# A change to a kernel

A Trainium2 kernel in raw Bass. Each change is traced through the code before it is run; then its result is given, and at the end why.

## The inputs

From the reference program:

~~~python
D_MODEL = 1024
BATCH = 1
SEQ = 256
DEPTH = 1
D_MIX = D_MODEL
HG_WIDTH = D_MIX // 2
HG_DK = 128
HG_DV = 128
HG_HEADS = HG_WIDTH // HG_DV
HG_CHUNK = 64
NSA_WIDTH = D_MIX - HG_WIDTH
NSA_DH = 64
NSA_HEADS = NSA_WIDTH // NSA_DH
NSA_KV_HEADS = 2
NSA_GROUP = NSA_HEADS // NSA_KV_HEADS
CMP_LEN = 32
CMP_STRIDE = 16
SLC_LEN = 64
SLC_TOPK = 16
WIN = 512
Q_BLOCK = 128
PLE_DIM = 256
PEER_HEADS = 8
PEER_NKEYS = 128
PEER_N = PEER_NKEYS * PEER_NKEYS
PEER_DKEY = 256
PEER_TOPK = 16
PEER_TOKEN_BLOCK = 128
EPS = 1e-6
KV_WIDTH = NSA_KV_HEADS * NSA_DH
SPLIT_SIZES = (HG_WIDTH, HG_WIDTH, HG_WIDTH, HG_WIDTH, NSA_WIDTH,
               KV_WIDTH, KV_WIDTH, KV_WIDTH, KV_WIDTH, KV_WIDTH, KV_WIDTH, 3 * NSA_HEADS)
SPLIT_POINTS = tuple(int(v) for v in np.cumsum(SPLIT_SIZES)[:-1])
D_IN = int(sum(SPLIT_SIZES))
DEPTH_2 = 2
SB_HEADS = 8
SB_HEAD_DIM = 64
SB_WIDTH = SB_HEADS * SB_HEAD_DIM
RET_HEADS = 4
RET_HEAD_DIM = 128
RET_WIDTH = RET_HEADS * RET_HEAD_DIM
def setup_inputs(seed=0):
    out = dict(first_inputs(seed))
    for name, value in second_inputs(seed + 1).items():
        if name != "x":
            out[name + "_2"] = value
    return out
def setup_inputs(seed=0):
    import zlib
    import numpy as np
    out = dict(_drawn_inputs(seed))
    spreads = {}
    factors = {'hg_lb_logits': 4.315,
     'hg_out_norm': 3.004,
     'nsa_q_norm': 2.741,
     'nsa_k_norm': 2.976,
     'ple_gate_norm': 8.0,
     'sb_q_gain_2': 8.0,
     'sb_k_gain_2': 8.0,
     'ret_out_gain_2': 7.243,
     'gla_b_alpha_2': 3.708,
     'gla_out_gain_2': 7.808,
     'ffn_norm_g_2': 3.412,
     'ffn_conv_b_2': 8.0}
    for name, (base, spread) in spreads.items():
        noise = np.random.default_rng([zlib.crc32(name.encode()), seed]).standard_normal(out[name].shape)
        drawn = base * np.exp(spread * noise) if base else spread * noise
        out[name] = __import__('jax').numpy.asarray(drawn.astype(out[name].dtype))
    for name, factor in factors.items():
        out[name] = (out[name] * factor).astype(out[name].dtype)
    return out
~~~

## The kernel

This version passes the check below. Parts that the changes do not touch are left out, as marked.

~~~python
from contextlib import ExitStack
import numpy as np
import concourse.bass as bass
from concourse import mybir
F32 = mybir.dt.float32
U32 = mybir.dt.uint32
F32R = mybir.dt.float32r
I32 = mybir.dt.int32
ALU = mybir.AluOpType
ACT = mybir.ActivationFunctionType
X = mybir.AxisListType.X
P = 128
T, D = 256, 1024
TT, KD = T // P, D // P
EPS = 1e-6
# ... lines 16 to 21 stand in the diff
CMP_LEN, CMP_STRIDE = 32, 16
NCMP = (T - CMP_LEN) // CMP_STRIDE + 1
PH, NK, TOPK = 8, 128, 16
PAIRS = PH * TOPK
HPAIR = 2
UNITS = PH // HPAIR * TT
UROWS = HPAIR * TOPK
GATHER_SLOTS = 8
# ... lines 30 to 51 left out
C_COLS = {}
_at = 0
for _name, _n in (("ident", P), ("dist", TT * T), ("cbias", TT * NH * NCMP), ("cmask", TT * NCMP),
                  ("cos", TT * 64), ("sin", TT * 64), ("decay", HH * T), ("negstrict", P), ("negones", P),
# ... lines 56 to 61 left out
def shape_constants():
# ... lines 63 to 72 left out
    dc = (t[:, :, None] - cend).astype(np.float64)
# ... lines 74 to 116 left out
PLAN = bank_plan()
ROOTS = ["mix1", "nsa_qk", "hg", "kc", "nsa_o", "peer", "ple", "mix2a", "sbqk", "ret", "ffn2a", "mix2b", "gla", "ffn2b"]
# ... lines 119 to 123 left out
def two_blocks(nc, a, consts, out):
    with ExitStack() as ctx:
        def sb(name, shape, dt=F32):
            return ctx.enter_context(nc.sbuf_tensor(name, shape, dt))
        def sem(name):
            return ctx.enter_context(nc.semaphore(name))
        h = sb("h", [P, TT, D])
        hn = sb("hn", [P, TT, D])
        xT = sb("xT", [P, KD, T])
        with ExitStack() as outside_ffn:
            mixed, proj, arena, k2tok, state, wX = (outside_ffn.enter_context(nc.sbuf_tensor(*t, F32)) for t in (
# ... lines 135 to 158 left out
        std = sb("std", [P, len(ROOTS), 32])
# ... lines 160 to 175 left out
        ps = ctx.enter_context(nc.psum_tensor("ps", [P, 8, 512], F32))
        psf = ps[:].rearrange("p b n -> p (b n)")
        ident = cst[:, slice(*C_COLS["ident"])]
        def cview(name):
            return cst[:, slice(*C_COLS[name])]
        def block(i, n=1):
            return arena[:, i:i + n, :].rearrange("p a n -> p (a n)")
        def grid(ap, b, c):
            return ap.rearrange("p (b c) -> p b c", b=b, c=c)
        def tokens(lo, n, tt=None):
            v = proj[:].rearrange("p (t n) -> p t n", t=TT)
            return v[:, :, lo:lo + n] if tt is None else v[:, tt, lo:lo + n]
        def pair(turn):
            return psf[:, turn * 1024:(turn + 1) * 1024]
        gbc = block(7)
        vblock = state[0:NH * NCMP, 0, 512:1024].rearrange("p (h d) -> p h d", h=NH)
        pc = state[:, 1, 512:512 + TT * NH * NCMP].rearrange("p (t n) -> p t n", t=TT)
        pcT = state[0:NH * NCMP, 2, 512:512 + TT * P].rearrange("p (t n) -> p t n", t=TT)
        p_raw, pT = grid(proj[:, 6144:6656], TT, T), grid(proj[:, 6656:7168], 2, T)
        rows = mixed[:].rearrange("p a n -> p (a n)")
        g_rows, cw_rows, pe_rows = rows[:, 0:P], grid(rows[:, P:3 * P], 2, P), grid(rows[:, 3 * P:5 * P], 2, P)
        first_rows = rows[0:FIRST_ROWS, 5 * P:6 * P]
        w1 = wX[:].rearrange("p (k l m) -> p k l m", k=2, l=CMP_LEN)
        keys_raw, keysT = grid(wX[:, 0:2048], 16, P), grid(wX[:, 2048:4096], 16, P)
        ple = grid(wX[:, 0:2048], TT, D)
# ... lines 201 to 206 stand in the diff
        x_in = [sem(f"x_in{tt}") for tt in range(TT)]
        chunk_loaded = [sem(f"chunk_loaded{i}") for i in range(RING)]
        chunk_done = sem("chunk_done")
        pair_read = [sem("pair_read0"), sem("pair_read1")]
        cols_turned, cols_ready = sem("cols_turned"), sem("cols_ready")
        h_ready, ss_ready, var_ready, std_ready = map(sem, ("h_ready", "ss_ready", "var_ready", "std_ready"))
        src_ready, turn_done, xT_ready = map(sem, ("src_ready", "turn_done", "xT_ready"))
        dve_chain, act_chain, pool_chain = map(sem, ("dve_chain", "act_chain", "pool_chain"))
        lb_in, lb_exp = sem("lb_in"), sem("lb_exp")
        sig_ready = sem("sig_ready")
        cl_forget, cl_log, cl_diff, cl_exp, cl_ready = map(sem, ("cl_forget", "cl_log", "cl_diff", "cl_exp", "cl_ready"))
        cl_a_done, cl_a_ready, cl_k2_turned, cl_k2_ready = map(sem, (
            "cl_a_done", "cl_a_ready", "cl_k2_turned", "cl_k2_ready"))
        cl_add_done, cl_state_ready, cl_o_done, cl_o_read = map(sem, (
            "cl_add_done", "cl_state_ready", "cl_o_done", "cl_o_read"))
        qk_ready, qk_turned, qk_read = map(sem, ("qk_ready", "qk_turned", "qk_read"))
        blk_ready, hid_done, hid_ready, kvc_done, kvc_ready = map(sem, (
            "blk_ready", "hid_done", "hid_ready", "kvc_done", "kvc_ready"))
        kcd_ready, kc_turned, kcT_ready, vb_done, vb_ready = map(sem, (
            "kcd_ready", "kc_turned", "kcT_ready", "vb_done", "vb_ready"))
        cs_done, cs_shift, cs_exp, pc_ready, pc_turned, pcT_ready, oc_done = map(sem, (
            "cs_done", "cs_shift", "cs_exp", "pc_ready", "pc_turned", "pcT_ready", "oc_done"))
        s_done, s_shift, s_exp, p_turned, pT_ready, pv_done, o_read = map(sem, (
            "s_done", "s_shift", "s_exp", "p_turned", "pT_ready", "pv_done", "o_read"))
        keys_turned, keysT_ready, sk_done, sk_read, ple_turned, pleT_ready = map(sem, (
            "keys_turned", "keysT_ready", "sk_done", "sk_read", "ple_turned", "pleT_ready"))
        best_exp, idx_ready, dots_done, gelu_done, weights_ready = map(sem, (
            "best_exp", "idx_ready", "dots_done", "gelu_done", "weights_ready"))
        u_landed, v_landed = ([sem(f"{side}_landed{i}") for i in range(GATHER_SLOTS)] for side in "uv")
        u_used, v_pe_used, v_dve_used, diag_ready, slots_taken, units_taken = map(sem, (
            "u_used", "v_pe_used", "v_dve_used", "diag_ready", "slots_taken", "units_taken"))
        sb_z, sb_l, sb_sp, sb_suf, sb_t, sb_w, sb_wm, sb_o, ret_s, ret_d, ret_o = map(sem, (
# ... lines 239 to 244 stand in the diff
            src = a[name if name in a else name + "_2"]
            weights[name] = src[0].rearrange("(k p) n -> p k n", p=P)
        for layer in range(2):
            weights[f"up{layer}"] = a["ffn_w_up_2"][layer].rearrange("(k p) (u n) -> p k u n", p=P, u=2)
            weights[f"down{layer}"] = a["ffn_w_down_2"][layer].rearrange("(k p) n -> p k n", p=P)
        def unit_scores(u):
            return proj[:, 2048 + 512 * u:2048 + 512 * (u + 1)]
        def chunk_width(name, c):
            return min(512, weights[name].shape[2] - 512 * c)
        def slot(i):
            return ring[:, i % RING, :]
        def product_slot(i):
            name, c = CHUNKS[i]
            n = chunk_width(name, c)
            return slot(i)[:, 0:KD * n].rearrange("p (k n) -> p k n", k=KD)
# ... lines 260 to 266 left out
        def read_out(i, side=None):
            turn_, used = PLAN[i]
            if turn_ is None:
                turn_ = side
            return pair_read[turn_], used[turn_] + 1
        def after(name):
            return {"peer": read_out(CHUNK_AT["w_out"] + 1), "ple": (h_ready, 2),
                    "mix2a": (h_ready, 3), "ffn2a": read_out(CHUNK_AT["even_w_out"] + 1),
                    "mix2b": read_out(CHUNK_AT["down0"] + FCH - 1, 1),
                    "ffn2b": read_out(CHUNK_AT["odd_w_out"] + 1),
                    "end": read_out(CHUNK_AT["down1"] + FCH - 1, 1)}[name]
        blockctx = ctx.enter_context(nc.Block())
        @blockctx.sync
        def _(sp):
            for tt in range(TT):
                sp.dma_start(h[:, tt, :], a["x"][0, tt * P:(tt + 1) * P, :]).then_inc(x_in[tt], 16)
            for i, (name, c) in enumerate(CHUNKS):
                if i >= RING:
                    sp.wait_ge(chunk_done, i - RING + 1)
# ... lines 286 to 294 left out
                else:
                    n = chunk_width(name, c)
                    sp.dma_start(product_slot(i), weights[name][:, :, 512 * c:512 * c + n]).then_inc(chunk_loaded[i % RING], 16)
# ... lines 298 to 301 left out
        def _(pe):
            mm = nc.tensor.matmul
            def turn(name):
                n = TURNS.index(name)
                src = mixed if name.startswith("out") else hn
                pe.wait_ge(src_ready, n + 1)
# ... lines 308 to 314 left out
            def begin(i):
                turn_, used = PLAN[i]
                pe.wait_ge(chunk_loaded[i % RING], 16 * (i // RING + 1))
                for side in (0, 1):
                    if turn_ in (None, side) and used[side]:
                        pe.wait_ge(pair_read[side], used[side])
# ... lines 321 to 334 left out
            def chunked_linear(n, dv, q1, k1, q2, k2, value, add_banks, o_banks):
                pe.wait_ge(cl_ready, n + 1)
                for hd in range(HH):
                    for tt in range(TT):
                        for cc in range(2):
                            at = slice(tt * P + cc * CH, tt * P + cc * CH + CH)
# ... lines 341 to 371 left out
            def head_turns(n, src, count, bank0):
                for j in range(count):
                    for tt in range(TT):
                        last = nc.tensor.transpose(ps[:, bank0 + j // 2, (j % 2) * T + tt * P:(j % 2) * T + (tt + 1) * P],
                                                   src(j, tt), ident)
                    if j % 2:
                        last.then_inc(qk_turned, 1)
            pe.wait_ge(ident_in, 16)
            pe.wait_ge(first_in, 32)
            nc.tensor.transpose(ps[:, 0, 0:FIRST_ROWS], first_rows, ident[0:FIRST_ROWS, 0:FIRST_ROWS]).then_inc(cols_turned, 1)
# ... lines 382 to 384 left out
            for c in range(7):
# ... lines 386 to 397 left out
                last.then_inc(chunk_done, 1)
# ... lines 399 to 409 left out
            for side in (0, 1):
                pe.wait_ge(pair_read[side], PLAN[i0 + 7][1][side])
# ... lines 412 to 414 left out
            pe.wait_ge(qk_ready, 1)
# ... lines 416 to 435 left out
            mm(ps[0:NH * NCMP, 1, T:T + P], cview("sel")[0:NCMP, :], kvc[:, 2:4, :], start=True, stop=True).then_inc(vb_done, 1)
# ... lines 437 to 441 left out
            pe.wait_ge(qk_read, 4)
# ... lines 443 to 498 left out
            def plain_product(name, n):
                i1 = CHUNK_AT[name]
                for c in range(n):
                    begin(i1 + c)
                    by_tokens(i1 + c, 0, 512, 0).then_inc(chunk_done, 1)
# ... lines 504 to 513 left out
            for c in range(PH // HPAIR):
                begin(i1 + c)
                by_features(i1 + c, 2 * HPAIR).then_inc(chunk_done, 1)
                pe.wait_ge(*read_out(i1 + c))
                q_ = grid(proj[:, (c % 2) * 1024:(c % 2 + 1) * 1024], 2 * HPAIR, T)
                for tt in range(TT):
# ... lines 520 to 522 left out
                    for hc in range(2 * HPAIR):
                        last = mm(ps[:, 4 + u % 4, hc * P:(hc + 1) * P], q_[:, hc, tt * P:(tt + 1) * P], keysT[:, 2 * HPAIR * c + hc, :],
                                  start=True, stop=True)
                    last.then_inc(sk_done, 1)
            for side in (0, 1):
                pe.wait_ge(pair_read[side], PLAN[i1 + 4][1][side])
            pe.wait_ge(p_in, 16)
            i1 = CHUNK_AT["ple_proj"]
            begin(i1)
            for tt in range(TT):
                for k in range(2):
                    last = nc.tensor.transpose(ps[:, 0, k * T + tt * P:k * T + (tt + 1) * P], p_raw[:, tt, k * P:(k + 1) * P], ident)
# ... lines 535 to 537 left out
            for tt in range(TT):
                for half_ in range(2):
                    for k in range(2):
                        last = mm(ps[:, 2 * tt + half_, :], pT[:, k, tt * P:(tt + 1) * P], w[:, k, 512 * half_:512 * half_ + 512],
                                  start=(k == 0), stop=(k == 1))
            last.then_inc(chunk_done, 1)
            pe.wait_ge(sk_read, UNITS)
            for u in range(UNITS):
                for b in range(UROWS):
                    if V_ON_PE[b % GATHER_SLOTS]:
# ... lines 548 to 550 left out
                        for half_ in range(2):
                            last = mm(ps[:, 4 + 2 * (u % TT) + half_, :], diags[n % DIAGS], v_slots[b % GATHER_SLOTS][:, 512 * half_:512 * half_ + 512],
                                      start=(u < TT and b == 0), stop=(u >= UNITS - TT and pe_rows_before(u, b + 1) == (u + 1) * PE_PER_UNIT),
                                      skip_group_check=True)
                        last.then_inc(v_pe_used, 1)
            turn("ple")
# ... lines 557 to 610 stand in the diff
                    d_ = block(u % 2)[:, 0:T + P]
                    v_ = [tokens(2560 + u * DK, DK, tt) for tt in range(TT)]
                    mm(ps[:, 4, u * DK:(u + 1) * DK], d_[:, 0:P], v_[0], start=True, stop=True)
                    mm(ps[:, 5, u * DK:(u + 1) * DK], d_[:, P:T], v_[0], start=True, stop=False)
                    mm(ps[:, 5, u * DK:(u + 1) * DK], d_[:, T:T + P], v_[1], start=False, stop=True).then_inc(ret_o, 1)
            turn("out2")
# ... lines 617 to 621 left out
            def conv_ffn(layer):
                turn("ffn2" + "ab"[layer])
                i1 = CHUNK_AT[f"up{layer}"]
                for c in range(FCH):
                    begin(i1 + c)
                    for u in range(2):
                        j = FUNITS * layer + 2 * c + u
                        hi, lo = (w[:].rearrange("p (k n) -> p k n", k=KD) for w in unit_split(j))
                        for f in range(2):
                            o = psf[:, 1024 * PLAN[i1 + c][0] + 512 * u + T * f:][:, 0:T]
                            for step, (w, x_) in enumerate(((hi, x_hi), (lo, x_hi), (hi, x_lo))):
                                if c == u == f == 0 and step == 2:
                                    pe.wait_ge(x_lo_ready, layer + 1)
                                for k in range(KD):
                                    last = mm(o, w[:, k, f * P:(f + 1) * P], x_[:, k, :], start=(step == k == 0), stop=(step == 2 and k == KD - 1))
                        last.then_inc(unit_done if u == 0 else chunk_done, 1)
                i1 = CHUNK_AT[f"down{layer}"]
                for c in range(FCH):
                    begin(i1 + c)
# ... lines 641 to 648 left out
                    last.then_inc(chunk_done, 1)
# ... lines 650 to 652 left out
            for n in range(7):
# ... lines 654 to 660 left out
                last.then_inc(chunk_done, 1)
                if n == 1:
                    pe.wait_ge(small_in, 32)
                    pe.wait_ge(*read_out(i1))
# ... lines 665 to 667 left out
            for side in (0, 1):
                pe.wait_ge(pair_read[side], PLAN[i1 + 7][1][side])
# ... lines 670 to 678 left out
        def _(act):
# ... lines 680 to 691 left out
            def root(name, w, p=P):
                k = ROOTS.index(name)
                act.wait_ge(var_ready, k + 1)
                do(std[0:p, k, 0:w], var[0:p, k, 0:w], ACT.Sqrt).then_inc(std_ready, 1)
# ... lines 696 to 704 left out
            def chunk(i):
                act.wait_ge(chunk_done, i + 1)
                return pair(PLAN[i][0]).rearrange("p (t n) -> p t n", t=TT)
            def copy_tokens(i, col, n=512):
                src = chunk(i)
                do(tokens(col, n), src[:, :, 0:n], ACT.Copy).then_inc(pair_read[PLAN[i][0]], 1)
# ... lines 711 to 722 left out
            def keys_to_tokens(n):
                for tt in range(TT):
                    act.wait_ge(cl_k2_turned, 2 * n + tt + 1)
                    do(k2tok[:, tt, :], ps[:, 5 + tt, :], ACT.Copy).then_inc(cl_k2_ready, 1)
            lo, hi = C_COLS["ident"]
            act.dma_start(cst[:, lo:hi], consts[:, lo:hi]).then_inc(ident_in, 16)
            act.dma_start(first_rows[G_MIX:G_MIX + KD, :], a["mix_norm"][0].rearrange("(r c) -> r c", c=P)).then_inc(first_in, 16)
# ... lines 730 to 737 left out
            act.wait_ge(chunk_done, i0 + 1)
            do(block(0), pair(PLAN[i0][0]), ACT.Sigmoid).then_inc(sig_ready, 1)
            act.wait_ge(chunk_done, i0 + 2)
            do(block(1), pair(PLAN[i0 + 1][0]), ACT.Sigmoid).then_inc(sig_ready, 1)
# ... lines 742 to 747 left out
            do(tokens(HGT, 512), src, ACT.Sigmoid).then_inc(sig_ready, 1)
# ... lines 749 to 751 left out
            do(tokens(NKS, T), src[:, 1, :].rearrange("p (t n) -> p t n", t=TT), ACT.Copy).then_inc(pair_read[PLAN[i0 + 5][0]], 1)
            src = chunk(i0 + 6)
            do(gates[:], src[:, :, T:T + 24], ACT.Sigmoid)
            do(tokens(NKW, T), src[:, :, 0:T], ACT.Copy).then_inc(pair_read[PLAN[i0 + 6][0]], 1)
# ... lines 756 to 758 left out
            for b, g in enumerate((G_NQ, G_NQ, G_KS, G_KW)):
                act.wait_ge(qk_turned, b + 1)
                dst = block(2)[:, 512 * b:512 * b + 512] if b < 2 else block(6)[:, 512 * (b - 2):512 * (b - 1)]
                do(dst, ps[:, 4 + b, :], ACT.Copy, scale=gcol[:, g:g + 1]).then_inc(qk_read, 1)
# ... lines 763 to 777 left out
            for i in range(TT * NH + 2):
                if i >= 2:
# ... lines 780 to 782 left out
                    do(block(3)[:, (u % 2) * 512:][:, 0:512].rearrange("p (a n) -> p a n", a=2)[:, :, 0:nk],
                       ps[:, 6 + u % 2, :].rearrange("p (a n) -> p a n", a=2)[:, :, 0:nk], ACT.Copy).then_inc(pT_ready, 1)
# ... lines 785 to 789 left out
            do(wX[:, 2048:4096], psf[:, 2048:4096], ACT.Copy).then_inc(keysT_ready, 1)
# ... lines 791 to 794 left out
            for c in range(PH // HPAIR):
                act.wait_ge(chunk_done, i1 + c + 1)
                do(proj[:, (c % 2) * 1024:(c % 2 + 1) * 1024], pair(PLAN[i1 + c][0]), ACT.Copy).then_inc(pair_read[PLAN[i1 + c][0]], 1)
                for u in range(TT * c, TT * (c + 1)):
                    act.wait_ge(sk_done, u + 1)
                    do(unit_scores(u), ps[:, 4 + u % 4, :], ACT.Copy).then_inc(sk_read, 1)
            act.wait_ge(ple_turned, 1)
            do(pT.rearrange("p k t -> p (k t)"), ps[:, 0, :], ACT.Copy).then_inc(pleT_ready, 1)
            act.wait_ge(chunk_done, CHUNK_AT["ple_proj"] + 1)
            for side in (0, 1):
                do(ple[:, side, :], pair(side), ACT.Copy).then_inc(pair_read[side], 1)
            def logits_exp(u):
                part = slice(u * UROWS, (u + 1) * UROWS)
# ... lines 808 to 810 left out
            for u in range(UNITS):
                part = slice(u * UROWS, (u + 1) * UROWS)
# ... lines 813 to 817 left out
                for b in range(UROWS):
                    if V_ON_PE[b % GATHER_SLOTS]:
# ... lines 820 to 822 left out
                        do(diags[n % DIAGS], ident, ACT.Copy, scale=gatew[:, u * UROWS + b:u * UROWS + b + 1]).then_inc(diag_ready, 1)
            squares("ple")
            root("ple", TT)
            turn("ple")
            i1 = CHUNK_AT["ple_gate_w"]
            for c in range(2):
                act.wait_ge(chunk_done, i1 + c + 1)
                do(proj[:, c * 1024:(c + 1) * 1024], pair(PLAN[i1 + c][0]), ACT.Sigmoid).then_inc(pair_read[PLAN[i1 + c][0]], 1)
            squares("mix2a")
# ... lines 832 to 851 stand in the diff
                    e = block(4 + i % 2)[:, 0:W]
# ... lines 853 to 860 stand in the diff
                    do(e, e, ACT.Exp, scale=-1.0).then_inc(act_chain, 1)
                    chain += 1
                    act.wait_ge(act_chain, chain)
                    do(e, e, ACT.Ln, bias=1.0).then_inc(sb_l, 1)
                if i >= 1:
                    u = i - 1
                    act.wait_ge(sb_t, u + 1)
# ... lines 868 to 873 stand in the diff
                name = "ffn2" + "ab"[layer]
                squares(name)
                root(name, TT)
                turn(name)
                for c in range(FCH):
                    act.wait_ge(conv_ready, layer * FCH + c + 1)
                    e = conv[:, c % 2]
                    do(e, e, ACT.Silu).then_inc(conv_silu, 1)
# ... lines 882 to 886 left out
            act.wait_ge(chunk_done, i1 + 1)
            do(gaT[:], pair(PLAN[i1][0])[0:16, 0:T], ACT.Copy).then_inc(pair_read[PLAN[i1][0]], 1)
            act.wait_ge(chunk_done, i1 + 2)
            do(block(0), pair(PLAN[i1 + 1][0]), ACT.Copy, scale=DK ** -0.5).then_inc(pair_read[PLAN[i1 + 1][0]], 1)
# ... lines 891 to 899 left out
            act.wait_ge(chunk_done, i1 + 3)
            do(block(2), pair(PLAN[i1 + 2][0]), ACT.Copy).then_inc(pair_read[PLAN[i1 + 2][0]], 1)
            decays(1)
            last_decay(1)
            copy_tokens(i1 + 3, 1024)
            copy_tokens(i1 + 4, 1536)
            for c in (4, 5):
                src = chunk(i1 + c + 1)
                do(tokens(512 * c, 512), src, ACT.Sigmoid).then_inc(sig_ready, 1)
# ... lines 909 to 913 left out
        def _(dve):
            v = nc.vector
            links = [0]
            def link(ins):
                links[0] += 1
                ins.then_inc(dve_chain, 1)
                dve.wait_ge(dve_chain, links[0])
            def rsqrt(name, src, w, p=P, width=None):
                k = ROOTS.index(name)
                v.tensor_scalar(var[0:p, k, 0:w], src, 1.0 / width, EPS, ALU.mult, ALU.add).then_inc(var_ready, 1)
                dve.wait_ge(std_ready, k + 1)
                link(v.reciprocal(rstd[0:p, k, 0:w], std[0:p, k, 0:w]))
                return rstd[0:p, k, 0:w]
            def norm(name, gain=None):
# ... lines 928 to 930 left out
                for tt in range(TT):
                    ins = v.tensor_scalar(hn[:, tt, :], h[:, tt, :], r[:, tt:tt + 1], None, ALU.mult)
                    if tt and gain is None:
                        ins.then_inc(src_ready, 1)
                    elif tt:
                        link(ins)
                if gain is not None:
                    dve.wait_ge(gain_in, 16)
                    v.tensor_tensor(hn[:], hn[:], gain.unsqueeze(1).broadcast_to((P, TT, D)), ALU.mult).then_inc(src_ready, 1)
# ... lines 940 to 948 left out
            def residual(name, n=2):
                i1 = CHUNK_AT[name]
                for c in range(n):
                    dve.wait_ge(chunk_done, i1 + c + 1)
                    o = h[:, :, 512 * c:512 * (c + 1)]
                    v.tensor_tensor(o, o, pair(PLAN[i1 + c][0]).rearrange("p (t n) -> p t n", t=TT), ALU.add)\
                        .then_inc(pair_read[PLAN[i1 + c][0]], 1)
            def over(ap, shape):
                return ap.unsqueeze(len(shape) - 1).broadcast_to(shape)
            def chunk_decays(n):
# ... lines 959 to 964 left out
                else:
                    v.tensor_tensor_scan(block(4), reset[:], block(3), 0.0, ALU.mult, ALU.add).then_inc(cl_diff, 1)
# ... lines 967 to 995 left out
            def heads_rms(name, x, sq, n, w):
                link(v.tensor_tensor(sq, x, x, ALU.mult))
                k = ROOTS.index(name)
                link(v.tensor_reduce(std[:, k, 0:n], grid(sq, n, w), X, ALU.add))
                return rsqrt(name, std[:, k, 0:n], n, width=w)
# ... lines 1001 to 1018 left out
            dve.wait_ge(sig_ready, 1)
            v.scalar_tensor_tensor(block(0), pair(PLAN[i0][0]), DK ** -0.5, block(0), ALU.mult, ALU.mult).then_inc(pair_read[PLAN[i0][0]], 1)
            dve.wait_ge(sig_ready, 2)
            for hd in range(HH):
                f = grid(block(1), HH, T)[:, hd, :]
                ins = v.tensor_scalar(f, f, lbw[:, 5, hd:hd + 1], lbw[:, 0, hd:hd + 1], ALU.mult, ALU.add)
                if hd == 0:
                    ins.then_inc(pair_read[PLAN[i0 + 1][0]], 1)
# ... lines 1027 to 1030 left out
            dve.wait_ge(sig_ready, 3)
            gate = tokens(HGT, 512)
            src = pair(PLAN[i0 + 3][0]).rearrange("p (t n) -> p t n", t=TT)
            v.tensor_tensor(gate, src, gate, ALU.mult).then_inc(pair_read[PLAN[i0 + 3][0]], 1)
# ... lines 1035 to 1043 left out
            dve.wait_ge(*read_out(i0 + 6))
            dve.wait_ge(*read_out(i0 + 5))
            dve.wait_ge(*read_out(i0 + 4))
# ... lines 1047 to 1062 left out
            ins.then_inc(qk_ready, 1)
# ... lines 1064 to 1107 left out
            v.tensor_tensor(pc3, pc3, over(cst8[:, 0, :], (P, TT * NH, NCMP)), ALU.subtract).then_inc(cs_shift, 1)
# ... lines 1109 to 1116 left out
            v.tensor_tensor(pc3, pc3, over(cst8[:, 2, :], (P, TT * NH, NCMP)), ALU.mult).then_inc(pc_ready, 1)
            dve.wait_ge(pc_turned, 1)
            v.tensor_copy(pcT.rearrange("p t n -> p (t n)"), ps[0:NH * NCMP, 1, 0:T]).then_inc(pcT_ready, 1)
            def shift(u):
# ... lines 1121 to 1123 left out
                s_ = grid(block(0, 2)[:, (u % 4) * 512:(u % 4 + 1) * 512], 2, T)[:, :, 0:nk]
                d_ = grid(cview("dist"), TT, T)[:, tt, 0:nk].unsqueeze(1).broadcast_to((P, 2, nk))
                link(v.scalar_tensor_tensor(s_, d_, -SLOPES[hd], grid(ps[:, 4 + u % 2, :], 2, T)[:, :, 0:nk], ALU.mult, ALU.add))
                v.tensor_reduce(nmx[:, u, :], s_, X, ALU.max, negate=True).then_inc(s_shift, 1)
            def combine(tt):
# ... lines 1129 to 1137 left out
                shape = (P, NH, DH)
# ... lines 1139 to 1154 left out
            ins.then_inc(src_ready, 1)
# ... lines 1156 to 1216 left out
            def expert_weights(u):
                w_ = gatew[:, u * UROWS:(u + 1) * UROWS]
# ... lines 1219 to 1225 left out
                v.tensor_tensor(w_, w_, dots[:, u * UROWS:(u + 1) * UROWS], ALU.mult).then_inc(weights_ready, 1)
                dve.wait_ge(weights_ready, u + 1)
            def weighted_row(u, b):
# ... lines 1229 to 1233 left out
                v.scalar_tensor_tensor(o, v_slots[b % GATHER_SLOTS], gatew[:, u * UROWS + b:u * UROWS + b + 1], o,
                                       ALU.mult, ALU.add).then_inc(v_dve_used, 1)
# ... lines 1236 to 1255 left out
            for u in range(UNITS):
# ... lines 1257 to 1276 left out
                if u >= UNITS - TT:
# ... lines 1278 to 1281 left out
                    v.tensor_tensor(h[:, tt, :], h[:, tt, :], psf[:, 2048 + D * tt:2048 + D * (tt + 1)], ALU.add).then_inc(h_ready, 1)
# ... lines 1283 to 1286 left out
            for c in range(2):
                dve.wait_ge(*read_out(i1 + c))
                g_ = grid(proj[:, c * 1024:(c + 1) * 1024], TT, 512)
                link(v.tensor_tensor(g_, g_, ple[:, :, 512 * c:512 * (c + 1)], ALU.mult))
                ins = v.tensor_tensor(h[:, :, 512 * c:512 * (c + 1)], h[:, :, 512 * c:512 * (c + 1)], g_, ALU.add)
# ... lines 1292 to 1295 left out
            dve.wait_ge(*read_out(i1))
            dve.wait_ge(*read_out(i1 + 1))
            k = ROOTS.index("sbqk")
            for tt in range(TT):
                ins = v.tensor_tensor(block(4 + tt), tokens(0, 1024, tt), tokens(0, 1024, tt), ALU.mult)
            link(ins)
            link(v.tensor_reduce(std[:, k, 0:32], grid(block(4, 2), 32, DH), X, ALU.add))
            r = rsqrt("sbqk", std[:, k, 0:32], 32, width=DH)
            for tt in range(TT):
# ... lines 1305 to 1334 stand in the diff
                        dve.wait_ge(sb_w, i - 1)
                    z, l = ps[:, 4 + i % 2, 0:W], block(4 + i % 2)[:, 0:W]
                    lb, sp_ = block(4 + i % 2)[:, W:2 * W], block(6 + i % 2)[:, 0:W]
                    v.scalar_tensor_tensor(lb, z, 0.0, l, ALU.min, ALU.subtract)
                    link(v.scalar_tensor_tensor(sp_, z, 0.0, l, ALU.max, ALU.add))
                    v.tensor_tensor(diagonal(sp_), diagonal(sp_), strict, ALU.mult).then_inc(sb_sp, 1)
                if 1 <= i <= NH:
                    u = i - 1
# ... lines 1343 to 1369 stand in the diff
                i, w = unit_weights(j)
                dve.wait_ge(chunk_loaded[i % RING], 16 * (i // RING + 1))
                if j >= 2:
                    before, k = unit_weights(j - 2)[0], (j - 2) % FUNITS
                    if k < 2 * FCH and k % 2 == 0:
                        dve.wait_ge(unit_done, (j - 2) // FUNITS * FCH + k // 2 + 1)
                    else:
                        dve.wait_ge(chunk_done, before + 1)
                v.tensor_copy(w_hi[j % 2][:], w).then_inc(hi_ready, 1)
                dve.wait_ge(hi_ready, j + 1)
                part = slice(0, FHALF // 2)
                v.tensor_tensor(w_lo[j % 2][:, part], w[:, part], w_hi[j % 2][:, part].bitcast(F32), ALU.subtract).then_inc(lo_ready, 1)
            def conv_ffn(layer):
# ... lines 1383 to 1387 left out
                n, g = TURNS.index(name), TURN_GAIN[name]
                dve.wait_ge(xT_ready, 4 * (n + 1))
                for k in range(KD):
# ... lines 1391 to 1394 left out
                for c in range(FCH):
                    dve.wait_ge(unit_done, layer * FCH + c + 1)
                    split(j + 2 * c + 2)
                    u_, v_ = (grid(pair(PLAN[i1 + c][0])[:, 512 * m:512 * m + 512], 2, T) for m in range(2))
# ... lines 1399 to 1404 left out
                    for back in (1, 2):
                        for f in range(2):
                            ins = v.scalar_tensor_tensor(e[:, f, back:T], u_[:, f, 0:T - back], tap(2 - back, f), e[:, f, back:T], ALU.mult, ALU.add)
# ... lines 1408 to 1410 left out
                    dve.wait_ge(chunk_done, i1 + c + 1)
                    split(j + 2 * c + 3)
                    dve.wait_ge(conv_silu, layer * FCH + c + 1)
                    v.tensor_tensor(e, e, v_, ALU.mult).then_inc(pair_read[PLAN[i1 + c][0]], 1)
                    dve.wait_ge(*read_out(i1 + c))
                    two = slice(2 * c, 2 * c + 2)
# ... lines 1417 to 1420 left out
                dve.wait_ge(chunk_done, CHUNK_AT[f"down{layer}"] + FCH)
                for tt in range(TT):
                    v.tensor_tensor(h[:, tt, :], h[:, tt, :], pair(tt), ALU.add).then_inc(pair_read[tt], 1)
# ... lines 1424 to 1428 left out
            for hd in range(HH):
                ins = v.tensor_scalar(block(1)[:, hd * T:(hd + 1) * T], psf[:, 2048 + T * hd:2048 + T * (hd + 1)],
                                      gcol[:, G_BAL + hd:G_BAL + hd + 1], None, ALU.add)
            ins.then_inc(cl_forget, 1)
            dve.wait_ge(cl_forget, 2)
            v.tensor_scalar(block(6), block(1), 0.0, 1.0 / 16.0, ALU.min, ALU.mult).then_inc(alpha_read, 1)
            dve.wait_ge(alpha_read, 1)
            dve.wait_ge(cl_log, 2)
# ... lines 1437 to 1443 stand in the diff
            chunk_states(1, GLA_DV, [[4, 7], [5, 6], [4, 7]])
            dve.wait_ge(cl_o_done, 4)
            link(v.tensor_copy(block(4, 2), psf[:, 0:2048]))
            r = heads_rms("gla", block(4, 2), block(6, 2), TT * HH, GLA_DV)
            o = grid(block(4, 2), TT * HH, GLA_DV)
            v.tensor_tensor(o, o, over(r, (P, TT * HH, GLA_DV)), ALU.mult).then_inc(cl_o_read, 1)
            dve.wait_ge(cl_o_read, 2)
            v.tensor_tensor(mixed[:], grid(block(4, 2), TT, 1024), tokens(2048, 1024), ALU.mult).then_inc(src_ready, 1)
# ... lines 1452 to 1455 left out
        def _(pool):
# ... lines 1457 to 1465 left out
            for col, n, src in ((G_OUT1, 4, a["hg_out_norm"][0]), (G_OUT1 + 4, 4, a["nsa_out_norm"][0]),
                                (G_PLE, KD, a["ple_gate_norm"][0]), (G_BAL, HH, a["gla_b_alpha_2"][0])):
                lines(col, n, src.rearrange("(r c) -> r c", c=P))
            for col, src in ((G_MIX2[0], a["mix_norm_g_2"]), (G_FFN2[0], a["ffn_norm_g_2"])):
                lines(col, 2 * KD, src.rearrange("l (r c) -> (l r) c", c=P))
# ... lines 1471 to 1483 left out
            for half_ in range(2):
                for kind in range(2):
                    pool.dma_start(w1[DH * half_:DH * half_ + DH, kind], a["cmp_w1"][0, kind].rearrange("(l d) m -> d l m", d=DH)).then_inc(w1_in, 16)
# ... lines 1487 to 1491 left out
            pool.wait_ge(src_ready, 2)
            pool.dma_start(p_raw, a["p"][0, 0].rearrange("(t p) d -> p t d", p=P)).then_inc(p_in, 16)
            def staged(side, u, half_, steps):
                pool.tensor_copy(stage[:, 2 * side + half_, :], routes[:, bass.ds(u * UROWS + half_ * TOPK, TOPK)]).then_inc(pool_chain, 1)
# ... lines 1496 to 1502 left out
            def gather_v(u, b):
                s_ = b % GATHER_SLOTS
# ... lines 1505 to 1509 left out
                pool.indirect_dma_start(v_slots[s_], None, a["peer_v"][0],
                                        bass.IndirectOffsetOnAxis(ap=stage[:, 2 + b // TOPK, b % TOPK:b % TOPK + 1], axis=0))\
                    .then_inc(v_landed[s_], 16)
# ... lines 1513 to 1554 left out
~~~

## The check

Each version is built for the chip and then run in the instruction-level simulator with its race detector on. The run must end, and the outputs must be finite and agree with the reference within bounds. A version can fail by a data race, a semaphore race, a deadlock, NaN or inf, wrong values, a read of memory that it has not written, or a refusal by the build. The simulator fills memory that was never written with NaN and refuses most reads of bytes that still belong to an earlier tile.

## Change 1, to the kernel above

~~~diff
--- before.py
+++ after.py
@@ -16,6 +16,7 @@
 BIG = 1e30
 CH = 64
 NCH = T // CH
+STICK_EVERY = 6
 HH, DK = 4, 128
 HG_DV, GLA_DV = 128, 256
 NH, NG, DH = 8, 2, 64
@@ -201,6 +202,8 @@
         xT_rows = xT[:].rearrange("p (t a) n -> p t (a n)", t=TT)
         v_slots = [mixed[:, 0, :], mixed[:, 1, :], xT_rows[:, 0, :], xT_rows[:, 1, :],
                    wX[:, 2048:3072], wX[:, 3072:4096], proj[:, 0:1024], proj[:, 1024:2048]]
+        rot, rot_sin = (wX[:, 0:2048].rearrange("p (t n) -> p t n", t=TT),
+                        state[:].rearrange("p c n -> p (c n)")[:, 0:2048].rearrange("p (t n) -> p t n", t=TT))
         diags = [state[:, 2, P * j:P * (j + 1)] for j in range(DIAGS)]
         gain_in, ident_in, consts_in, first_in, rows_blank, rows_in, w1_in, small_in, keys_in, p_in = map(sem, (
             "gain_in", "ident_in", "consts_in", "first_in", "rows_blank", "rows_in", "w1_in", "small_in", "keys_in", "p_in"))
@@ -239,6 +242,7 @@
             "sb_z", "sb_l", "sb_sp", "sb_suf", "sb_t", "sb_w", "sb_wm", "sb_o", "ret_s", "ret_d", "ret_o"))
         conv_ready, conv_silu, hidden_ready, x_lo_ready = map(sem, ("conv_ready", "conv_silu", "hidden_ready", "x_lo_ready"))
         hi_ready, lo_ready, lo2_ready, unit_done = map(sem, ("hi_ready", "lo_ready", "lo2_ready", "unit_done"))
+        sb_read, ret_sq, ret_gated = map(sem, ("sb_read", "ret_sq", "ret_gated"))
         ple_sig, alpha_done, alpha_read, out_stored = map(sem, ("ple_sig", "alpha_done", "alpha_read", "out_stored"))
         weights = {}
         for name in ("w_in", "w_out", "peer_wq", "ple_gate_w", "even_w_in", "even_w_out", "odd_w_in", "odd_w_out"):
@@ -557,54 +561,85 @@
             plain_product("ple_gate_w", 2)
             turn("mix2a")
             i1 = CHUNK_AT["even_w_in"]
-            for c in range(7):
+            for c in range(3):
                 begin(i1 + c)
                 by_tokens(i1 + c, 0, 512, 0).then_inc(chunk_done, 1)
             pe.wait_ge(qk_ready, 2)
             head_turns(1, lambda j, tt: tokens(j * P, P, tt), 8, 4)
-            pe.wait_ge(qk_ready, 3)
-            for side in (0, 1):
-                pe.wait_ge(pair_read[side], PLAN[i1 + 7][1][side])
-            rot = block(4, 2).rearrange("p (t n) -> p t n", t=TT)
-            head_turns(2, lambda j, tt: rot[:, tt, j * P:(j + 1) * P], 8, 0)
             sqT, skT = grid(block(0), 4, T), grid(block(1), 4, T)
             rT = grid(block(2, 2), 8, T)
             def sticks(u):
                 at = slice(DH * (u % 2), DH * (u % 2) + DH)
                 mm(ps[:, 4 + u % 2, 0:T], skT[at, u // 2, 0:P], sqT[at, u // 2, :], start=True, stop=True)
                 mm(ps[:, 4 + u % 2, T:T + P], skT[at, u // 2, P:T], sqT[at, u // 2, P:T], start=True, stop=True).then_inc(sb_z, 1)
-            pe.wait_ge(qk_read, 8)
-            sticks(0)
-            sticks(1)
-            for i in range(NH + 2):
+            def suffixes(i):
+                pe.wait_ge(sb_sp, i + 1)
+                if i >= 2:
+                    pe.wait_ge(sb_t, i - 1)
+                sp_ = block(6 + i % 2)[:, 0:T + P]
+                o = ps[:, 6 + i % 2, :]
+                mm(o[:, 0:P], cview("negstrict"), sp_[:, 0:P], start=True, stop=True)
+                mm(o[:, P:T], cview("negstrict"), sp_[:, P:T], start=True, stop=False)
+                mm(o[:, P:T], cview("negones"), sp_[:, T:T + P], start=False, stop=True)
+                mm(o[:, T:T + P], cview("negstrict"), sp_[:, T:T + P], start=True, stop=True).then_inc(sb_suf, 1)
+            def stuck(u):
+                pe.wait_ge(sb_wm, u + 1)
+                if u >= 2:
+                    pe.wait_ge(sb_read, u - 1)
+                w_ = block(6 + u % 2)[:, T + P:2 * (T + P)]
+                v_ = [tokens(1024 + u * DH, DH, tt) for tt in range(TT)]
+                o = ps[:, 6 + u % 2, T + P:512]
+                mm(o[:, 0:DH], w_[:, 0:P], v_[0], start=True, stop=True)
+                mm(o[:, DH:2 * DH], w_[:, P:T], v_[0], start=True, stop=False)
+                mm(o[:, DH:2 * DH], w_[:, T:T + P], v_[1], start=False, stop=True).then_inc(sb_o, 1)
+            def head_step(i):
+                if i >= 2:
+                    stuck(i - 2)
                 if i < NH:
-                    pe.wait_ge(sb_sp, i + 1)
-                    if i >= 2:
-                        pe.wait_ge(sb_t, i - 1)
-                    sp_ = block(6 + i % 2)[:, 0:T + P]
-                    o = ps[:, 6 + i % 2, :]
-                    mm(o[:, 0:P], cview("negstrict"), sp_[:, 0:P], start=True, stop=True)
-                    mm(o[:, P:T], cview("negstrict"), sp_[:, P:T], start=True, stop=False)
-                    mm(o[:, P:T], cview("negones"), sp_[:, T:T + P], start=False, stop=True)
-                    mm(o[:, T:T + P], cview("negstrict"), sp_[:, T:T + P], start=True, stop=True).then_inc(sb_suf, 1)
+                    suffixes(i)
                 if i + 2 < NH:
                     sticks(i + 2)
-                if i >= 2:
-                    u = i - 2
-                    pe.wait_ge(sb_wm, u + 1)
-                    if u == 0:
-                        pe.wait_ge(qk_read, 12)
-                    w_ = block(6 + u % 2)[:, T + P:2 * (T + P)]
-                    v_ = [tokens(1024 + u * DH, DH, tt) for tt in range(TT)]
-                    mm(ps[:, 0, u * DH:(u + 1) * DH], w_[:, 0:P], v_[0], start=True, stop=True)
-                    mm(ps[:, 1, u * DH:(u + 1) * DH], w_[:, P:T], v_[0], start=True, stop=False)
-                    mm(ps[:, 1, u * DH:(u + 1) * DH], w_[:, T:T + P], v_[1], start=False, stop=True).then_inc(sb_o, 1)
+            free = 1 - PLAN[i1 + 6][0]
+            def rope_turns(kind):
+                pe.wait_ge(qk_ready, 3 + kind)
+                if kind == 0:
+                    pe.wait_ge(pair_read[free], PLAN[i1 + 7][1][free])
+                else:
+                    pe.wait_ge(qk_read, 9)
+                for j in range(HH):
+                    for tt in range(TT):
+                        last = nc.tensor.transpose(psf[:, 1024 * free + j * T + tt * P:][:, 0:P],
+                                                   rot[:, tt, (HH * kind + j) * P:(HH * kind + j + 1) * P], ident)
+                last.then_inc(qk_turned, 1)
+            n = 0
+            for c in range(3, 7):
+                begin(i1 + c)
+                w = product_slot(i1 + c)
+                for tt in range(TT):
+                    o = psf[:, 1024 * PLAN[i1 + c][0] + 512 * tt:][:, 0:512]
+                    for k in range(KD):
+                        last = mm(o, xT[:, k, tt * P:(tt + 1) * P], w[:, k, :], start=(k == 0), stop=(k == KD - 1))
+                        n += 1
+                        if k == KD - 1 and tt == TT - 1:
+                            last.then_inc(chunk_done, 1)
+                        if n == STICK_EVERY:
+                            pe.wait_ge(qk_read, 8)
+                            sticks(0)
+                            sticks(1)
+                        elif n % STICK_EVERY == 0 and n // STICK_EVERY - 2 < NH + 1:
+                            head_step(n // STICK_EVERY - 2)
+                        if c == 6 and n % 16 in (4, 14):
+                            rope_turns(n % 16 // 8)
+            head_step(NH + 1)
             for i in range(HH + 1):
                 if i < HH:
-                    if i >= 2:
+                    if i < 2:
+                        pe.wait_ge(qk_read, 10)
+                    else:
                         pe.wait_ge(ret_d, i - 1)
-                    mm(ps[:, 2 + i % 2, 0:T], rT[:, 4 + i, 0:P], rT[:, i, :], start=True, stop=True)
-                    mm(ps[:, 2 + i % 2, T:T + P], rT[:, 4 + i, P:T], rT[:, i, P:T], start=True, stop=True).then_inc(ret_s, 1)
+                    o = psf[:, 1024 * free + 512 * (i % 2):][:, 0:T + P]
+                    mm(o[:, 0:T], rT[:, 4 + i, 0:P], rT[:, i, :], start=True, stop=True)
+                    mm(o[:, T:T + P], rT[:, 4 + i, P:T], rT[:, i, P:T], start=True, stop=True).then_inc(ret_s, 1)
                 if i >= 1:
                     u = i - 1
                     pe.wait_ge(ret_d, u + 1)
@@ -832,20 +867,16 @@
             root("mix2a", TT)
             turn("mix2a")
             i1 = CHUNK_AT["even_w_in"]
-            for c in range(6):
+            for c in range(3):
                 copy_tokens(i1 + c, 512 * c)
-                if c == 2:
+                if c == 1:
                     root("sbqk", 32)
-            src = chunk(i1 + 6)
-            do(tokens(3072, 512), src, ACT.Sigmoid).then_inc(sig_ready, 1)
             for b, g in enumerate((G_SBQ, G_SBQ, G_SBK, G_SBK)):
                 act.wait_ge(qk_turned, 4 + b + 1)
                 do(block(b // 2)[:, 512 * (b % 2):512 * (b % 2) + 512], ps[:, 4 + b, :], ACT.Copy,
                    scale=gcol[:, g:g + 1]).then_inc(qk_read, 1)
-            for b in range(4):
-                act.wait_ge(qk_turned, 8 + b + 1)
-                do(block(2, 2)[:, 512 * b:512 * b + 512], ps[:, b, :], ACT.Copy).then_inc(qk_read, 1)
             W = T + P
+            free = 1 - PLAN[i1 + 6][0]
             chain = 0
             for i in range(NH + 1):
                 if i < NH:
@@ -853,8 +884,6 @@
                     act.wait_ge(sb_z, i + 1)
                     if i >= 2:
                         act.wait_ge(sb_sp, i - 1)
-                    if i < 2:
-                        act.wait_ge(qk_turned, 12)
                     do(e, ps[:, 4 + i % 2, 0:W], ACT.Abs).then_inc(act_chain, 1)
                     chain += 1
                     act.wait_ge(act_chain, chain)
@@ -868,6 +897,19 @@
                     if u >= 2:
                         act.wait_ge(sb_o, u - 1)
                     do(block(6 + u % 2)[:, W:2 * W], block(4 + u % 2)[:, W:2 * W], ACT.Exp).then_inc(sb_w, 1)
+                if i in (2, 5, 7):
+                    c = 3 + (2, 5, 7).index(i)
+                    copy_tokens(i1 + c, 512 * c)
+                if i == NH:
+                    for kind in range(2):
+                        act.wait_ge(qk_turned, 8 + kind + 1)
+                        do(block(2 + kind), pair(free), ACT.Copy).then_inc(qk_read, 1)
+            src = chunk(i1 + 6)
+            do(tokens(3072, 512), src, ACT.Silu).then_inc(pair_read[PLAN[i1 + 6][0]], 1)
+            act.wait_ge(ret_o, HH)
+            do(block(5)[:, 0:512], ps[:, 4, :], ACT.Square).then_inc(ret_sq, 1)
+            act.wait_ge(ret_gated, 1)
+            do(block(5)[:, 512:1024], ps[:, 5, :], ACT.Square).then_inc(ret_sq, 1)
             root("ret", TT * HH)
             turn("out2")
             def conv_ffn(layer):
@@ -1305,30 +1347,27 @@
                 q = grid(tokens(0, 1024, tt), 2 * NH, DH)
                 ins = v.tensor_tensor(q, q, over(r[:, tt * 16:(tt + 1) * 16], (P, 2 * NH, DH)), ALU.mult)
             ins.then_inc(qk_ready, 1)
-            dve.wait_ge(*read_out(i1 + 3))
-            dve.wait_ge(*read_out(i1 + 4))
-            shape = (P, 2 * HH, 64)
-            for tt in range(TT):
-                x_ = tokens(1536, 1024, tt).rearrange("p (h e d) -> p h e d", h=2 * HH, e=2)
-                o = block(4 + tt).rearrange("p (h e d) -> p h e d", h=2 * HH, e=2)
+            def rope(tt, kind):
+                dve.wait_ge(*read_out(i1 + 3 + kind))
+                shape = (P, HH, 64)
+                at = slice(HH * kind * P, HH * (kind + 1) * P)
+                x_, o, t_ = (x.rearrange("p (h e d) -> p h e d", h=HH, e=2) for x in (
+                    tokens(1536 + 512 * kind, 512, tt), rot[:, tt, at], rot_sin[:, tt, at]))
                 cos, sin = (grid(cview(n_), TT, 64)[:, tt, :].unsqueeze(1).broadcast_to(shape) for n_ in ("cos", "sin"))
-                t_ = block(6 + tt).rearrange("p (h e d) -> p h e d", h=2 * HH, e=2)
                 v.tensor_tensor(t_[:, :, 0, :], x_[:, :, 1, :], sin, ALU.mult)
                 v.tensor_tensor(t_[:, :, 1, :], x_[:, :, 0, :], sin, ALU.mult)
                 v.tensor_tensor(o[:, :, 0, :], x_[:, :, 0, :], cos, ALU.mult)
                 link(v.tensor_tensor(o[:, :, 1, :], x_[:, :, 1, :], cos, ALU.mult))
                 v.tensor_tensor(o[:, :, 0, :], o[:, :, 0, :], t_[:, :, 0, :], ALU.subtract)
                 ins = v.tensor_tensor(o[:, :, 1, :], o[:, :, 1, :], t_[:, :, 1, :], ALU.add)
-            ins.then_inc(qk_ready, 1)
-            dve.wait_ge(sig_ready, 4)
-            gate = tokens(3072, 512)
-            src = pair(PLAN[i1 + 6][0]).rearrange("p (t n) -> p t n", t=TT)
-            v.tensor_tensor(gate, src, gate, ALU.mult).then_inc(pair_read[PLAN[i1 + 6][0]], 1)
+                if tt == TT - 1:
+                    ins.then_inc(qk_ready, 1)
+            free, gate = 1 - PLAN[i1 + 6][0], tokens(3072, 512)
             W = T + P
             def diagonal(ap):
                 return grid(ap, 3, P)[:, 0:3:2, :]
             strict = cview("sbmask").unsqueeze(1).broadcast_to((P, 2, P))
-            for i in range(NH + 2):
+            for i in range(NH + 3):
                 if i < NH:
                     dve.wait_ge(sb_l, i + 1)
                     if i >= 2:
@@ -1343,27 +1382,36 @@
                     dve.wait_ge(sb_suf, u + 1)
                     lb = block(4 + u % 2)[:, W:2 * W]
                     v.tensor_tensor(lb, lb, ps[:, 6 + u % 2, 0:W], ALU.add).then_inc(sb_t, 1)
-                if i >= 2:
+                if 2 <= i < NH + 2:
                     u = i - 2
                     dve.wait_ge(sb_w, u + 1)
                     w_ = diagonal(block(6 + u % 2)[:, W:2 * W])
                     v.tensor_tensor(w_, w_, strict, ALU.mult).then_inc(sb_wm, 1)
+                if i in (3, 4, 6, 7):
+                    rope(i % 2 if i > 4 else i - 3, i // 5)
+                if i >= 3:
+                    u = i - 3
+                    dve.wait_ge(sb_o, u + 1)
+                    v.tensor_copy(mixed[:, :, u * DH:(u + 1) * DH], grid(ps[:, 6 + u % 2, W:512], TT, DH)).then_inc(sb_read, 1)
             for i in range(HH):
                 dve.wait_ge(ret_s, i + 1)
                 if i >= 2:
                     dve.wait_ge(ret_o, i - 1)
-                if i < 2:
-                    dve.wait_ge(sb_o, NH)
                 dc = grid(cview("decay"), HH, T)[:, i, :]
-                v.tensor_tensor(block(i % 2)[:, 0:T], ps[:, 2 + i % 2, 0:T], dc, ALU.mult)
-                v.tensor_tensor(block(i % 2)[:, T:W], ps[:, 2 + i % 2, T:W], dc[:, 0:P], ALU.mult).then_inc(ret_d, 1)
-            v.tensor_copy(mixed[:, :, 0:512], grid(psf[:, 0:1024], TT, 512))
+                s_ = psf[:, 1024 * free + 512 * (i % 2):][:, 0:W]
+                v.tensor_tensor(block(i % 2)[:, 0:T], s_[:, 0:T], dc, ALU.mult)
+                v.tensor_tensor(block(i % 2)[:, T:W], s_[:, T:W], dc[:, 0:P], ALU.mult).then_inc(ret_d, 1)
+            dve.wait_ge(*read_out(i1 + 6))
             dve.wait_ge(ret_o, HH)
-            link(v.tensor_copy(block(4), psf[:, 2048:3072]))
-            r = heads_rms("ret", block(4), block(5), TT * HH, DK)
-            o = grid(block(4), TT * HH, DK)
-            link(v.tensor_tensor(o, o, over(r, (P, TT * HH, DK)), ALU.mult))
-            v.tensor_tensor(mixed[:, :, 512:1024], grid(block(4), TT, 512), gate, ALU.mult).then_inc(src_ready, 1)
+            v.tensor_tensor(block(4)[:, 512:1024], ps[:, 5, :], gate[:, 1, :], ALU.mult).then_inc(ret_gated, 1)
+            dve.wait_ge(ret_sq, 1)
+            link(v.tensor_tensor(block(4)[:, 0:512], ps[:, 4, :], gate[:, 0, :], ALU.mult))
+            dve.wait_ge(ret_sq, 2)
+            k = ROOTS.index("ret")
+            link(v.tensor_reduce(std[:, k, 0:TT * HH], grid(block(5), TT * HH, DK), X, ALU.add))
+            r = rsqrt("ret", std[:, k, 0:TT * HH], TT * HH, width=DK)
+            v.tensor_tensor(mixed[:, :, 512:1024].rearrange("p t (h d) -> p t h d", h=HH), block(4).rearrange("p (t h d) -> p t h d", t=TT, h=HH),
+                            grid(r, TT, HH).unsqueeze(3).broadcast_to((P, TT, HH, DK)), ALU.mult).then_inc(src_ready, 1)
             turn("out2")
             residual("even_w_out")
             def split(j):
@@ -1437,7 +1485,7 @@
             link(v.scalar_tensor_tensor(block(3), block(5), -1.0 / 16.0, block(6), ALU.mult, ALU.add))
             chunk_decays(1)
             for c in (4, 5):
-                dve.wait_ge(sig_ready, 5 + c - 4)
+                dve.wait_ge(sig_ready, c)
                 g_ = tokens(512 * c, 512)
                 src = pair(PLAN[i1 + c + 1][0]).rearrange("p (t n) -> p t n", t=TT)
                 v.tensor_tensor(g_, src, g_, ALU.mult).then_inc(pair_read[PLAN[i1 + c + 1][0]], 1)
~~~

### Trace

1. Hunks in order.
- Constant `STICK_EVERY = 6`.
- Views `rot` (wX columns 0:2048) and `rot_sin` (the first 2048 flattened columns of `state`).
- Semaphores `sb_read`, `ret_sq`, `ret_gated`.
- PE: three plain chunks, then four chunks with stick work interleaved. Stick outputs move to banks 6/7 columns 384:512. Rope turns and retention scores go into pair `free`.
- ACT: chunk copies spread over the head loop, Silu instead of Sigmoid, squares taken from banks 4/5.
- DVE: `rope` spread over i = 3, 4, 6, 7, output copies into `mixed`, gating before the norm.
- GLA wait changes from `5 + c - 4` to `c`.

2. PE schedule by hand. KD*TT = 16 matmuls per chunk, so n runs 1..64. n=6 issues sticks 0 and 1. n=12, 18, ..., 60 give head_step 0..8 (60//6-2 = 8 < 9). head_step(9) follows the loop. For c=6, n=52 gives `52 % 16 // 8` = 0 and n=62 gives 14//8 = 1. Every unit is issued once: sticks 0..7, suffixes 0..7, stuck 0..7.

3. Does the early PE/ACT/DVE cycle deadlock? begin(5), after n=32, needs chunk 3 read if pairs alternate. ACT reads it at i=2 after `sb_t` 2, which needs suffixes(1) at n=18. begin(6), after n=48, needs chunk 4. ACT reads that at i=5 after `sb_t` 5, which needs suffixes(4) at n=36. DVE reaches i=5 through rope(0,0) and rope(1,0), which need only chunk 3, and through `sb_o` 1 and 2 (n=24 and 30). All are issued earlier.

4. Is chunk 5 read before rope_turns(0) at n=52? `pe.wait_ge(pair_read[free], PLAN[i1 + 7][1][free])` needs ACT i=7. ACT there needs `sb_z` 8 (sticks(7) in head_step(5), n=42) and `sb_t` 7, hence suffixes(6) at n=48. DVE i=6 runs rope(0,1) on chunk 4, already copied at ACT i=5, and takes `sb_o` 4 from head_step(5). Nothing needs head_step(7), so this proceeds.

5. rope_turns(1) at n=62 waits for `qk_read` 9. ACT gives it at i=8, after `sb_t` 8 (suffixes(7), n=54) and `sb_o` 6 (stuck(5), n=54). `qk_ready` 4 comes from DVE i=7, before its `sb_o` 5 wait. ACT then waits for `qk_turned` 10, given at n=62 after nine prior increments (4+4+1). The tail closes too: stuck(6) needs `sb_wm` 7 and `sb_read` 5, stuck(7) needs `sb_wm` 8 and `sb_read` 6, from DVE i=8, 7, 9 and 8. DVE i=10 takes `sb_o` 8.

6. Banks 6/7 now hold suffixes (0:384) and outputs (384:512). The PSUM page makes any two engines in one bank and quadrant a collision, even on disjoint columns. After stuck(0) in head_step(2), PE immediately writes suffixes(2) to bank 6. Can DVE be copying output 0 then? DVE copies it at i=3, but earlier in that trip it executes `dve.wait_ge(sb_suf, u + 1)` with u=2, so suffixes(2) is complete. The next PE write, stuck(2), waits for `sb_wm` 3 (DVE i=4) and `sb_read` 1. A middle trip, u=4, has the same order: copy at i=7 after `sb_suf` 7, with stuck(6) held by `sb_read` 5. The last units have no later suffixes. DVE's own read of suffix u precedes `sb_wm` u+1, which stuck(u) awaits.

7. `start=True` clears bits of the whole bank. The stuck group of two matmuls and the suffix group are each closed before another group starts in that bank. The chunk accumulation interrupted by stick work lies in banks 0..3, while sticks, suffixes and outputs lie in 4..7. Rope turns use pair `free`, the one chunk 6 does not use.

8. Banks 4/5: ACT Abs of unit i≥2 waits for `sb_sp` i-1, so DVE has finished with the previous z there. sticks(i+2) follows suffixes(i), which waited for `sb_sp` i+1. Sticks 0 and 1 wait for `qk_read` 8. For retention squares, ACT takes bank 4 while DVE takes bank 5. DVE enters bank 4 only after `ret_sq` 1, and ACT enters bank 5 only after `ret_gated` 1. That exchange cannot overlap or cycle.

9. The removed ACT wait `qk_turned` 12 protected blocks 4/5 while they held the rotated rows. Those rows are now in wX, and ACT's `root("sbqk", 32)` puts it after DVE's reduce of blocks 4/5. The removed `qk_read` 12 protected banks 0/1 from stuck, which no longer writes there. Retention scores instead wait for `qk_read` 10, after both ACT reads of pair `free`.

10. Who else owns the new buffers? `ple` shares wX 0:2048, and DVE read it before rope. The v_slots in wX start at 2048. `state` is indexed to 1024 per row, so if rows are exactly that wide `rot_sin` covers rows 0 and 1 and leaves `diags` in row 2. Its allocation line is left out, as is the destination of the `small_in` loads. GLA and FFN uses come after `turn("out2")`.

11. Data reaching readers: chunks 3, 4, 5 go to columns 1536, 2048, 2560. rope reads 1536 + 512*kind after `read_out(i1 + 3 + kind)`. Stick values at 1024 were copied before `qk_read` 8. Retention values at 2560 are covered by the pair_read wait of step 4. `block(2)` holds q heads and `block(3)` k heads in j*T + tt*P order, matching rT. Transposes read `rot` after `qk_ready` 3 or 4, incremented at tt=1; ScalarE and VectorE queues are strict FIFO, and the in-place rope step follows a `link`.

12. Does DVE overwrite block 0/1 while sticks still read? Its scores write follows `ret_s`, behind every stick matmul, and MATMULs complete in order. In `mixed`, columns u*DH for two tokens match the [DH, DH] halves of 384:512.

13. Arithmetic: Silu equals the former sigmoid times source. Squares are taken before gating, then gated * rstd equals the former normalised * gate. Bank 4 is token tile 0 and bank 5 tile 1, so block(5) gives eight sums in (t, h) order. The final operand has three free dims, which fits the 3-D pattern named in the Trainium skill's page on DVE operands. Each DVE PSUM read uses one PSUM tensor.

14. Semaphore totals: chunk 6 still gives one pair_read increment, now from ACT. The retention sigmoid drops out of `sig_ready`, so three earlier increments leave GLA at 4 and 5, which the changed wait uses. `qk_ready` ends at 4; no printed later wait uses it.

15. Nothing printed yields a race, cycle or wrong value. The riskiest new access is DVE's output copy from banks 6/7 beside PE suffixes. It is closed by the `sb_suf` wait earlier in the same trip and by `pe.wait_ge(sb_read, u - 1)`. Remaining risk lies in the unseen allocation of `state` and in the unseen bank plan. The forecast is a pass.

Verdict before the run: it passes the check (chance of passing: 85 in 100).

### Result

The version passed the check. It also gave the right result on a Trainium2 chip.

## Why change 1 passed

A near version failed with a data race:

~~~text
PsumBankConflict: PSUM bank conflict (core 0): Activation READ(ps) and the earlier DVE READ(ps) both use PSUM bank 4, partitions 0-31, and nothing orders them: the earlier instruction is DVE instruction #919 and engine Activation is only synchronized with DVE instructions through #918.
Prior Instruction I-8486 : DVE TensorTensor wait:S[ret_o]>=4 out=[dt.float32@arena_set+4096:[[8192, 128], [1, 1024]]] in=[dt.float32@ps_set+2048:[[4096, 128], [1, 1024]], dt.float32@proj_set+3072:[[7168, 128], [3584, 2], [1, 512]]] op=AluOpType.mult  update:S[dve_chain]++1
[cut]
~~~

From that version to this one:

~~~diff
--- before.py
+++ after.py
@@ -243,5 +243,5 @@
         conv_ready, conv_silu, hidden_ready, x_lo_ready = map(sem, ("conv_ready", "conv_silu", "hidden_ready", "x_lo_ready"))
         hi_ready, lo_ready, lo2_ready, unit_done = map(sem, ("hi_ready", "lo_ready", "lo2_ready", "unit_done"))
-        sb_read, ret_sq = sem("sb_read"), sem("ret_sq")
+        sb_read, ret_sq, ret_gated = map(sem, ("sb_read", "ret_sq", "ret_gated"))
         ple_sig, alpha_done, alpha_read, out_stored = map(sem, ("ple_sig", "alpha_done", "alpha_read", "out_stored"))
         weights = {}
@@ -908,5 +908,7 @@
             do(tokens(3072, 512), src, ACT.Silu).then_inc(pair_read[PLAN[i1 + 6][0]], 1)
             act.wait_ge(ret_o, HH)
-            do(block(5), psf[:, 2048:3072], ACT.Square).then_inc(ret_sq, 1)
+            do(block(5)[:, 0:512], ps[:, 4, :], ACT.Square).then_inc(ret_sq, 1)
+            act.wait_ge(ret_gated, 1)
+            do(block(5)[:, 512:1024], ps[:, 5, :], ACT.Square).then_inc(ret_sq, 1)
             root("ret", TT * HH)
             turn("out2")
@@ -1402,6 +1404,8 @@
             dve.wait_ge(*read_out(i1 + 6))
             dve.wait_ge(ret_o, HH)
-            link(v.tensor_tensor(grid(block(4), TT, 512), grid(psf[:, 2048:3072], TT, 512), gate, ALU.mult))
+            v.tensor_tensor(block(4)[:, 512:1024], ps[:, 5, :], gate[:, 1, :], ALU.mult).then_inc(ret_gated, 1)
             dve.wait_ge(ret_sq, 1)
+            link(v.tensor_tensor(block(4)[:, 0:512], ps[:, 4, :], gate[:, 0, :], ALU.mult))
+            dve.wait_ge(ret_sq, 2)
             k = ROOTS.index("ret")
             link(v.tensor_reduce(std[:, k, 0:TT * HH], grid(block(5), TT * HH, DK), X, ALU.add))
@@ -1482,5 +1486,5 @@
             chunk_decays(1)
             for c in (4, 5):
-                dve.wait_ge(sig_ready, 5 + c - 4)
+                dve.wait_ge(sig_ready, c)
                 g_ = tokens(512 * c, 512)
                 src = pair(PLAN[i1 + c + 1][0]).rearrange("p (t n) -> p t n", t=TT)
~~~

The place most easily broken is the retention tail, where ScalarE and VectorE both read the same output in banks 4 and 5. `ret_o` orders both readers only after TensorE, not against each other. The PSUM page states the rule: two engines in one bank and quadrant collide, reads against reads included.

The near version squared `psf[:, 2048:3072]` on ScalarE while VectorE multiplied the same range by `gate`, each behind `wait_ge(ret_o, HH)`. Its message names those two reads in bank 4, with Activation synchronised with DVE only through #918 while the read is #919.

This version crosses the readers. ScalarE starts on bank 4 while VectorE starts on bank 5. `act.wait_ge(ret_gated, 1)` holds ScalarE out of bank 5 until VectorE's read has completed, and `dve.wait_ge(ret_sq, 1)` holds VectorE out of bank 4 until the square has completed. Each increment sits on the first read and precedes that engine's own wait, so there is no cycle.

The near version also kept `dve.wait_ge(sig_ready, 5 + c - 4)`, which asks for 6. With the retention Sigmoid gone, the code gives three increments plus two for GLA, so 5 at most: a likely hang behind the race, not run to that point. `dve.wait_ge(sig_ready, c)` asks for 4 and 5.

The trace in hindsight. Step 8 decided it: it closes the exchange over banks 4 and 5 with `ret_sq` and `ret_gated`, the very exchange whose absence made the near version race. Step 14 recounts `sig_ready` correctly to 4 and 5. Step 15 ranks the copy from banks 6/7 as riskiest; its ordering holds, but the near run shows banks 4/5 as the place that broke. Step 10 rested on a left-out allocation for `state` ("if rows are exactly that wide"), and steps 3 and 7 leaned on the unprinted bank plan. The pass shows that neither broke this run.

To carry over. When a change lets ScalarE and VectorE both read one matmul result, check for a semaphore between the two readers in each PSUM bank, since a shared wait on TensorE does not order them. When it also drops an increment, recount the later waits on that semaphore.
